# A change to a kernel

A Trainium2 kernel in Tile. Each change is traced through the code before it is run; then its result is given, and at the end why.

## The inputs

From the reference program:

~~~python
D_MODEL = 1024
BATCH = 1
SEQ = 1024
DEPTH = 1
DEC_BATCH = 8
DEC_SEQ = 8
PAST_LEN = 256
PAGE_SIZE = 128
GDN_HEADS = 4
GDN_DK = 128
GDN_DV = 128
GDN_QKV = GDN_HEADS * (2 * GDN_DK + GDN_DV)
CONV_W = 4
GDN_CHUNK = 64
NSA_HEADS = 8
NSA_KV_HEADS = 2
NSA_HD = 64
NSA_REP = NSA_HEADS // NSA_KV_HEADS
CMP_LEN = 32
CMP_STRIDE = 16
SEL_BLOCK = 64
N_SEL = 16
WINDOW = 512
Q_BLOCK = 128
SAMPLE_Q_BLOCK = 1
NSA_KV_W = 2 * NSA_KV_HEADS * NSA_HD
MIX_W = GDN_HEADS * GDN_DV + NSA_HEADS * NSA_HD
D_FF = (8 * D_MODEL + 3 * 256 - 1) // (3 * 256) * 256
IN_SIZES = (GDN_QKV, GDN_HEADS, GDN_HEADS, GDN_HEADS * GDN_DV,
            NSA_HEADS * NSA_HD, NSA_KV_W, NSA_KV_W, NSA_KV_W, 3 * NSA_HEADS)
IN_SPLITS = tuple(int(s) for s in np.cumsum(IN_SIZES)[:-1])
N_IN = sum(IN_SIZES)
NEG_INF = -1e30
FORCE_BONUS = 1e4
EPS = 1e-6
kernel_name = "hybrid_gdn_nsa_decode_step"
~~~

The reference program's inputs, by name, type and shape:

~~~text
x_prompt: float32 [1, 1024, 1024]
x_sample: float32 [8, 8, 1024]
cache_cmp_kv: float32 [1, 20, 128, 2, 2, 64]
cache_slc_kv: float32 [1, 20, 128, 2, 2, 64]
page_table: int32 [8, 2]
cache_win_kv: float32 [1, 8, 256, 2, 2, 64]
state_gdn: float32 [1, 8, 4, 128, 128]
state_conv: float32 [1, 8, 3, 1536]
norm_mix: float32 [1, 1024]
w_in: float32 [1, 1024, 3360]
conv_w: float32 [1, 4, 1536]
gdn_a_log: float32 [1, 4]
gdn_dt_bias: float32 [1, 4]
gdn_norm: float32 [1, 128]
nsa_cmp_w: float32 [1, 32, 2, 64, 64]
nsa_cmp_pe: float32 [1, 32, 2, 64]
nsa_norm: float32 [1, 64]
w_out: float32 [1, 1024, 1024]
norm_ffn: float32 [1, 1024]
w_ffn_in: float32 [1, 1024, 5632]
w_ffn_out: float32 [1, 2816, 1024]
norm_final: float32 [1024]
~~~

## The kernel

This version passes the check below. Parts that the changes do not touch are left out, as marked.

~~~python
from contextlib import ExitStack
import concourse.bass as bass
import concourse.tile as tile
from concourse import mybir
from concourse._compat import with_exitstack
from concourse.masks import make_identity
F32 = mybir.dt.float32
F32R = mybir.dt.float32r
I32 = mybir.dt.int32
BF16 = mybir.dt.bfloat16
AF = mybir.ActivationFunctionType
OP = mybir.AluOpType
PSUM = bass.MemoryType.PSUM
DRAM = bass.MemoryType.DRAM
D = 1024
# ... lines 16 to 31 left out
class Piece:
    def __init__(self, name, t0, nt, samples):
# ... lines 34 to 37 left out
        self.sub = self.n // k
        self.subs = [(i * self.sub, self.sub) for i in range(k)]
        self.tiles = [(t, i * 128, 128) for i, t in enumerate(range(t0, t0 + nt))]
        if samples:
            self.tiles.append((8, self.np, NS))
class Filler:
    def __init__(self):
        self.gens, self.left, self.on = [], 0.0, False
    def add(self, gen):
        self.gens.append(gen)
        return gen
    def run(self, us):
        self.left += us
        while self.left > 0 and self.gens:
            self._step()
        self.left = min(self.left, 0.0)
    def drain(self, gen=None):
        while self.gens and (gen is None or gen in self.gens):
            self._step()
    def _step(self):
        self.on = True
        try:
            self.left -= next(self.gens[0])
        except StopIteration:
            self.gens.pop(0)
        self.on = False
class TwoPools:
    EARLY = ("sc", "B", "D", "A", "ia", "ix", "ixT", "itmp", "xz", "egs", "E0", "kn0", "vb0", "am0", "aT0", "qd0")
    def __init__(self, early):
        self.early, self.late = early, None
    def tile(self, shape, dtype, name, tag=None, bufs=1):
        return (self.early if tag in self.EARLY else self.late).tile(shape, dtype, name=name, tag=tag or name, bufs=bufs)
# ... lines 70 to 73 left out
def hybrid_step(ctx, tc, I, O, NA=4):
    nc = tc.nc
    A = Piece("a", 0, NA, False)
    B = Piece("b", NA, 8 - NA, True)
# ... lines 78 to 81 left out
    wpool = ctx.enter_context(tc.tile_pool(name="wpool", bufs=1))
    small = ctx.enter_context(tc.tile_pool(name="small", bufs=1))
    psum = ctx.enter_context(tc.tile_pool(name="psum", bufs=1, space=PSUM))
    ctx.enter_context(nc.allow_low_precision("exact hi/lo parts of float32 operands"))
    ctx.enter_context(nc.allow_non_contiguous_dma("small strided loads"))
    fl = Filler()
    def mm(*a, **k):
        if fl.on:
# ... lines 90 to 94 left out
    fill = fl.run
# ... lines 96 to 109 left out
    def rsqrt(out, ss, scale, eps, n, tag="rs"):
        t = small.tile([128, 16], F32, name="rs_t", tag=tag, bufs=4)
# ... lines 112 to 147 left out
    def x_rows(t, c0=0, c1=D):
        if t < 8:
            return I["x_prompt"][0, t * 128:(t + 1) * 128, c0:c1]
        return I["x_sample"].rearrange("s t c -> (s t) c")[:, c0:c1]
    def sumsq(src, ss, m, width):
        scr = small.tile([128, width], F32, name="sq", tag=f"sq{width}", bufs=1)
        nc.scalar.activation(scr[0:m], src, AF.Square, accum_out=ss)
    def norm(xt, m, gb, out, dump, ss=None):
        if ss is None:
            ss = small.tile([128, 1], F32, name="n_ss", tag="n_ss", bufs=4)
            nc.scalar.activation(dump[0:m], xt[0:m], AF.Square, accum_out=ss[0:m])
        r = small.tile([128, 1], F32, name="n_r", tag="n_r", bufs=4)
# ... lines 160 to 162 left out
    def parts_T(out, m, hi, lo, c0, ps=pd, st=None):
        for q in range(2):
            if ps is pf:
# ... lines 166 to 171 left out
            split(hi[:, 4 * q:4 * q + 4, c0:c0 + m], lo[:, 4 * q:4 * q + 4, c0:c0 + m], v)
        if st is not None and m == NS:
            beside(st, hi[:, :, c0:c0 + m], lo[:, :, c0:c0 + m])
# ... lines 175 to 178 left out
    def make_hT(P, pool, xpool, dpool, tag, bufs):
# ... lines 180 to 183 left out
        for t, c0, m in P.tiles:
            xt = xpool.tile([128, D], F32, name="xt", tag=tag, bufs=bufs)
            nc.sync.dma_start(xt[0:m], x_rows(t))
            dump = dpool.tile([128, D], BF16, name="dump", tag="dump", bufs=1)
            norm(xt, m, gb0[0], xt, dump)
            ready.append((xt, m, hi, lo, c0, pf if P is B else pd, st))
            parts_T(*ready.pop(0))
        return hi, lo, st
    def right(name):
        return tc.alloc_tile_pool(name=name, bufs=1, side="right", reuse_waits="tile")
    hb, ha, hs = right("hb"), right("ha"), right("hs")
    gb0 = []
    x0 = tc.alloc_tile_pool(name="x0", bufs=1, reuse_waits="tile")
    def first_rows():
        hi = ha.tile([128, 8, A.n], F32R, name="hT", tag="hT", bufs=1)
        lo = ha.tile([128, 8, A.n], F32R, name="lT", tag="lT", bufs=1)
        xs = [x0.tile([128, D], F32, name="xt", tag=f"x{i}", bufs=1) for i in range(A.nt)]
        nc.sync.dma_start(xs[0], x_rows(A.t0))
# ... lines 202 to 206 left out
        for i in range(4):
            raws.append(load_raw([(I["w_in"][0, 256 * i:256 * i + 256, C_SLC:C_SLC + 256], 0)], 2, 256, "wt", x0, f"w{i}"))
            if i:
                nc.sync.dma_start(xs[i], x_rows(A.t0 + i))
        gb = small.tile([128, D], F32, name="gb", tag="gb", bufs=1)
        gb0.append(gb)
# ... lines 213 to 217 left out
        def norm_in(i):
            dump = x0.tile([128, D], BF16, name="dump", tag="dump", bufs=1)
            return norm(xs[i], 128, gb, xs[i], dump)
        def cols(i):
            parts_T(xs[i], 128, hi, lo, 128 * i, pm)
        def selection(i):
# ... lines 224 to 230 left out
            o = (A.t0 + i) * 128
# ... lines 232 to 249 left out
    after = tc.issue_after(last.ins if hasattr(last, "ins") else last)
# ... lines 251 to 323 left out
    for i in range(2):
        cw_row = small.tile([4, 768], F32, name="cw_row", tag="xn", bufs=2)
# ... lines 326 to 349 left out
    kvm = tc.alloc_tile_pool(name="kvm", bufs=1)
# ... lines 351 to 361 left out
    gg, dcs, eds, egs, bes = (kvm.tile([128, 9, 4], F32, name=n) for n in ("gg", "dcs", "eds", "egs", "bes"))
# ... lines 363 to 380 left out
    def in_proj(P, hT, pool, pool1):
        hi, lo, st_ = hT
        w_in = I["w_in"][0]
        def feature(c0, evac):
            w = [load_w([(w_in[512 * k:512 * k + 512, c0:c0 + 128], 0)], 4, 128, "wi") for k in range(2)]
            for s0, ns in P.subs:
                acc = pd()
                for k in range(8):
                    wh, wl = w[k // 4]
                    mm3(acc[:, 0:ns], wh[:, k % 4], wl[:, k % 4], hi[:, k, s0:s0 + ns], lo[:, k, s0:s0 + ns],
                        k == 0, k == 7)
                    if k == 7:
                        evac(s0, ns, acc)
                    yield pe_us(3 * ns)
        def token(parts, n, evac):
            w = [load_w([(w_in[256 * k:256 * k + 256, c0:c0 + m], c) for c0, m, c in parts], 2, n, "wt")
                 for k in range(4)]
            for t, c0, m in P.tiles:
                acc = pd()
                for k in range(8):
# ... lines 401 to 403 left out
                    else:
                        rows(acc, n, hi[:, k, c0:c0 + m], lo[:, k, c0:c0 + m], wh[:, k % 2], wl[:, k % 2],
                             k == 0, k == 7)
                    if k == 7:
# ... lines 408 to 412 left out
                        evac(t, c0, m, acc)
                    yield pe_us((2 if m == NS else 3) * n)
        def evac_small(t, c0, m, acc):
# ... lines 416 to 434 left out
        def part1():
            yield from token([(C_WIN, 256, 0), (C_NG, 24, 256), (C_BA, 8, 280)], 288, evac_small)
            nx = 3 + P.np + (11 * NSEQ if P.samples else 0)
            ny = nx - 3
            for f in range(12):
# ... lines 440 to 444 left out
                def evac(s0, ns, acc, xp=xp, xs=xs):
                    npr = min(ns, P.np - s0)
                    nc.scalar.activation(xp[:, 3 + s0:3 + s0 + npr], acc[:, 0:npr], AF.Copy)
# ... lines 448 to 450 left out
                yield from feature(C_QKV + 128 * f, evac)
# ... lines 452 to 460 left out
                th = xp[:, 0:ny]
                nc.scalar.activation(th, y, AF.Tanh)
                nc.vector.scalar_tensor_tensor(y, th, 1.0, y, op0=OP.add, op1=OP.mult)
# ... lines 464 to 469 left out
            for q in range(2):
                def evac(t, c0, m, acc, q=q):
                    th = pool1.tile([128, 256], F32, name="gth", tag="gth", bufs=2)
                    nc.scalar.activation(th[0:m], acc[0:m, 0:256], AF.Tanh, scale=0.5)
                    nc.vector.tensor_scalar(th[0:m], th[0:m], 0.5, 0.5, op0=OP.mult, op1=OP.add)
                    nc.vector.tensor_tensor(th[0:m], acc[0:m, 0:256], th[0:m], op=OP.mult)
                    nc.sync.dma_start(gs_d[row0(t):row0(t) + m, 256 * q:256 * q + 256], th[0:m])
                yield from token([(C_GATE + 256 * q, 256, 0)], 256, evac)
        def part2():
            if P is B:
                yield from token([(C_SLC, 256, 0)], 256, lambda t, c0, m, acc: kv_evac("s", t, m, acc))
            def cmp_evac(t, c0, m, acc):
# ... lines 482 to 486 left out
            yield from token([(C_CMP, 256, 0)], 256, cmp_evac)
            for f in range(4):
                qt = pool.tile([128, P.n], F32, name="qt", tag="y", bufs=2)
                def evac(s0, ns, acc, qt=qt, f=f):
                    nc.scalar.activation(qt[:, s0:s0 + ns], acc[:, 0:ns], AF.Copy, scale=qsc[:, f:f + 1])
                yield from feature(C_NQ + 128 * f, evac)
# ... lines 493 to 509 left out
    def token_scalars(P):
# ... lines 511 to 513 left out
        def tmp(w, name):
            return small.tile([128, 5, w], F32, name=name, tag=name, bufs=1)[:, 0:n]
# ... lines 516 to 539 left out
        nc.vector.tensor_tensor(gg[:, t0:t1], z, bc(nega[:, None, :], [128, n, 4]), op=OP.mult)
        for a, b, m, U, same in ((t0, min(t1, 8), 128, umr, bc(ones, [128, 128])), (8, t1, NS, um_sr, same_s)):
            if a < b:
                w = 4 * (b - a)
                p = pm(name="pdc")
                g = gg[0:m, a:b].rearrange("p t h -> p (t h)")
# ... lines 546 to 551 left out
                dT = small.tile([32, 128], F32, name="dT", tag="sq128", bufs=1)
# ... lines 553 to 573 left out
    def u4(pool, name, bufs=1, p=128, n=512, tag=None):
# ... lines 575 to 578 left out
    def gdn_G(gp, t, m):
# ... lines 580 to 582 left out
        for i in (1, 0, 2):
            x = gp.tile([128, 4, 128], F32, name="sc", tag="sc" if i else "B", bufs=2 if i else 1)
            nc.sync.dma_start(x[:, :, 0:m], sT_d[4 * i:4 * i + 4, :, row0(t):row0(t) + m].rearrange("f p t -> p f t"))
            sc.append(x)
# ... lines 587 to 595 left out
        pwT = u4(gp, "pwT", tag="A")
# ... lines 597 to 601 left out
        ss = small.tile([128, 8], F32, name="ss", tag="ss8", bufs=2)
        kn, vb = (u4(gp, n, tag=f"{n}{par}") for n in ("kn", "vb"))
        for i, (x, dst) in enumerate(((kr, kn), (qT, None), (vr, vb))):
# ... lines 605 to 611 left out
            if dst is not None:
                nc.scalar.activation(dst[0:m], p[0:m], AF.Copy)
        r = small.tile([128, 8], F32, name="r8", tag="r8", bufs=2)
        rsqrt(r[0:m], ss[0:m], 1.0, EPS, 8)
        br = small.tile([128, 8], F32, name="br", tag="br", bufs=2)
# ... lines 617 to 633 left out
        be = small.tile([128, 4], F32, name="be", tag="be", bufs=4)
        nc.vector.tensor_tensor(be[0:m], bes[0:m, t], br[0:m, 4:8], op=OP.mult)
        nc.vector.tensor_tensor(h4(vb, m), h4(vb, m), bc(br[0:m, 0:4, None], [m, 4, 128]), op=OP.mult)
        rq = small.tile([128, 8], F32, name="rq", tag="rq", bufs=4)
# ... lines 638 to 732 left out
    def gdn_out(gp, t, m, po, rq):
        gs = u4(gp, "gs", tag="gs")
        nc.sync.dma_start(gs[0:m], gs_d[row0(t):row0(t) + m])
        ss = small.tile([128, 4], F32, name="oss", tag="oss", bufs=2)
# ... lines 737 to 739 left out
        r = small.tile([128, 4], F32, name="orr", tag="orr", bufs=2)
        rsqrt(r[0:m], ss[0:m], 1.0 / 128, EPS, 4)
        nc.vector.tensor_tensor(r[0:m], r[0:m], rq[0:m, 0:4], op=OP.mult)
        on = u4(gp, "on", tag="nw")
# ... lines 744 to 783 left out
    def gdn_sample(gp, R, xz):
# ... lines 785 to 787 left out
        def state(s):
            x = gp.tile([128, 4, 128], F32, name="Ss", tag=("B", "E0", "E1")[s % 3])
# ... lines 790 to 800 left out
        wq = gp.tile([128, 4, NSEQ, 2, TS], F32, name="wq", tag="A", bufs=1)
# ... lines 802 to 824 left out
        vn = u4(gp, "vn", tag="A")
# ... lines 826 to 851 left out
    def gdn_start(pool, tiles):
        gp = TwoPools(pool)
        t, c0, m = tiles[0]
        R = gdn_G(gp, t, m)
        return gp, (R, gdn_blocks(gp, R))
    def gdn(name, tiles, start):
        nonlocal gz, Zf_s
        gp, before = start
# ... lines 860 to 872 left out
        for t, c0, m in tiles[1:]:
# ... lines 874 to 894 left out
    def compress_prompt(pool, n0, n):
        cwt = load_cmpw(pool, "cmpw")
        s0 = n0 // 8 * 8
        cmpT = pool.tile([128, 2, 8, 2, n0 + n + 1 - s0], F32, name="cmpT", tag="cmpT", bufs=1)
        for t in range(s0 // 8, (n0 + n + 1) // 8):
            st = pool.tile([128, 256], F32, name="cst", tag="cst", bufs=2)
            nc.sync.dma_start(st, kv_rows("c", t).rearrange("t c g d -> t (c g d)"))
            cmp_T(st, cmpT, 8 * t - s0)
# ... lines 903 to 910 left out
        compress(cwt, cmpT, n0 - s0, n, evac)
# ... lines 912 to 962 left out
    def pieces(nt, front):
        k = -(-(front + 128 * nt) // 512)
        out, c = [], 0
        for i in range(k):
            w = 128 * (nt // k + (1 if i >= k - nt % k else 0)) + (front if i == 0 else 0)
            out.append((c, w))
# ... lines 969 to 993 left out
    def attention(tiles, name, after=None):
        ap_ = tc.alloc_tile_pool(name="ap" + name, bufs=1, reuse_waits="tile")
        t_end = tiles[-1][0] + 1
        for g in range(2):
# ... lines 998 to 1007 left out
            for t, c0, m in tiles:
                attend(ap_, g, t, KV)
                if after is not None and (g, t) == EARLY_AT:
                    after()
        ap_.release()
    def attend(ap_, g, t, KV):
# ... lines 1014 to 1023 left out
        sums4 = small.tile([128, 4, 3], F32, name="sums", tag="sums", bufs=2)
        branches = [("s", 0, t + 1, ramp, 896 - 128 * t), ("w", w0 * 128, t + 1 - w0, wramp, 512 - 128 * (t - w0))]
        for hp in range(2):
            pt = {}
            for j in range(2):
# ... lines 1029 to 1031 left out
                mx = small.tile([128, 8], F32, name="mx", tag="mx", bufs=3)
# ... lines 1033 to 1061 left out
                nm = small.tile([128, 3], F32, name="nm", tag="nm", bufs=3)
                co = small.tile([128, 2], F32, name="co", tag="co", bufs=3)
# ... lines 1064 to 1079 left out
            for br, k0, nt, base, b0 in branches:
                for i in range(nt):
                    jobs.append((br, i, 128, KV[br][1][:, k0 // 128 + i].rearrange("p e d -> p (e d)")))
            acc = pacc()
            groups, i = [], 0
            while i < len(jobs):
                k = 2 if jobs[i][0] != "c" else 1
                groups.append(jobs[i:i + k])
# ... lines 1088 to 1095 left out
            for gi, two in enumerate(groups):
# ... lines 1097 to 1111 left out
                ready.append((gi, ph, pl))
# ... lines 1113 to 1128 left out
        f = small.tile([128, 4], F32, name="fsel", tag="fsel", bufs=2)
# ... lines 1130 to 1134 left out
    def nsa_out(pool, t, m, osb, h0, nh):
# ... lines 1136 to 1138 left out
        ss = small.tile([128, 8], F32, name="ss8", tag="ss8n", bufs=2)
        nc.vector.tensor_reduce(ss[0:m, 0:nh], sq[0:m].rearrange("p (h d) -> p h d", h=nh), axis=mybir.AxisListType.X,
                                op=OP.add)
        r = small.tile([128, 8], F32, name="r8n", tag="r8n", bufs=2)
# ... lines 1143 to 1147 left out
    def sample_attention(sp):
# ... lines 1149 to 1210 left out
        for a in range(4):
# ... lines 1212 to 1232 left out
                        nc.tensor.transpose(pk[:, 256 * s + 128 * i:256 * s + 128 * i + 128],
                                            kv[br, s, i][:, 0:128], ident)
                kT = sp.tile([128, 512], F32, name="skT", tag="skT", bufs=SB)
                nc.scalar.activation(kT, pk, AF.Copy)
                fill(0.6)
                p = pm(name="sps")
                for s in range(2):
                    nc.tensor.matmul(p[:, 0:256], qpad[:, 2 * a + s], kT[:, 256 * s:256 * s + 256],
                                     start=s == 0, stop=s == 1)
                for s in range(2):
                    nc.tensor.matmul(p[:, 256:320], qpad[:, 2 * a + s], KnT[br], start=s == 0, stop=s == 1)
                st = sp.tile([128, 384], F32, name="sst" + br, tag="sst" + br, bufs=SB)
                nc.gpsimd.memset(st[:, 320:384], 0.0)
                nc.vector.tensor_tensor_reduce(out=st[:, 0:256], in0=p[:, 0:256], in1=base if br == "s" else wbase,
                                               scale=1.0, scalar=NEG,
                                               op0=OP.add, op1=OP.max, accum_out=mx[:, 2 * bi:2 * bi + 1])
                nc.vector.tensor_tensor_reduce(out=st[:, 256:320], in0=p[:, 256:320],
                                               in1=nbase[:, a].rearrange("p s t -> p (s t)"), scale=1.0,
                                               scalar=mx[:, 2 * bi:2 * bi + 1], op0=OP.add, op1=OP.max,
                                               accum_out=mx[:, 2 * bi + 1:2 * bi + 2])
                sc[br] = (st, mx[:, 2 * bi + 1:2 * bi + 2], bi)
            fill(0.6)
            p = pm(name="sps")
            for s in range(2):
                nc.tensor.matmul(p[:, 0:128], qpad[:, 2 * a + s], ckT_s, start=s == 0, stop=s == 1)
            st = sp.tile([128, 128], F32, name="sstc", tag="sstc", bufs=SB)
            nc.vector.tensor_tensor_reduce(out=st, in0=p[:, 0:128], in1=cbase[:, a].rearrange("p s n -> p (s n)"),
                                           scale=1.0, scalar=NEG, op0=OP.add, op1=OP.max, accum_out=mx[:, 0:1])
            sc["c"] = (st, mx[:, 0:1], 0)
            for br in "csw":
                st, cur, bi = sc[br]
                nc.vector.tensor_tensor(nm[:, bi:bi + 1], cur, nslope, op=OP.mult)
                e = st if br == "c" else st[:, 0:320]
                nc.scalar.activation(e, e, AF.Exp, scale=slope, bias=nm[:, bi:bi + 1], accum_out=sums[:, bi:bi + 1])
            co = sp.tile([128, 3], F32, name="sco", tag="sco", bufs=SB)
            nc.vector.reciprocal(co, sums)
            nc.vector.tensor_tensor(co, co, gcol[:, a], op=OP.mult)
            pT = {}
            for br in "csw":
                st, cur, bi = sc[br]
                nc.vector.tensor_scalar(st, st, co[:, bi:bi + 1], None, op0=OP.mult)
                fill(0.8)
                pp = pm(name="spp")
                if br == "c":
                    nc.tensor.transpose(pp[:, 0:128], st, ident)
                    t_ = sp.tile([128, 128], F32, name="spTc", tag="spTc", bufs=SB)
                    nc.scalar.activation(t_, pp[:, 0:128], AF.Copy)
                else:
                    for i in range(3):
                        nc.tensor.transpose(pp[:, 128 * i:128 * i + 128], st[:, 128 * i:128 * i + 128], ident)
                    t_ = sp.tile([128, 384], F32, name="spT" + br, tag="spT" + br, bufs=SB)
                    nc.scalar.activation(t_[:, 0:256], pp[:, 0:256], AF.Copy)
                    nc.vector.tensor_copy(t_[:, 256:384], pp[:, 256:384])
                pT[br] = t_
            fill(0.8)
            for s in range(2):
                o = oacc[:, (2 * a + s) * 64:(2 * a + s) * 64 + 64]
                mms = [(cv_s, pT["c"][:, 64 * s:64 * s + 64])]
                for br in "sw":
                    for i in range(2):
                        mms.append((kv[br, s, i][:, 128:256], pT[br][:, 128 * i + 64 * s:128 * i + 64 * s + 64]))
                    mms.append((Vn[br][:, 128:256], pT[br][:, 256 + 64 * s:256 + 64 * s + 64]))
                for i, (l, r) in enumerate(mms):
                    nc.tensor.matmul(o, l, r, start=i == 0, stop=i == len(mms) - 1)
        oT = sp.tile([128, 8, NS], F32, name="soT", tag="soT", bufs=1)
        nc.scalar.activation(oT.rearrange("p h (s t) -> p h s t", t=TS),
                             oacc.rearrange("p (s h t) -> p h s t", s=NSEQ, h=8), AF.Copy)
        osb = sp.tile([128, 512], F32, name="sosb", tag="sosb", bufs=1)
        for g in range(2):
            po = pm(name="spo")
            for r in range(4):
                nc.tensor.transpose(po[0:NS, 64 * r:64 * r + 64], oT[64 * g:64 * g + 64, 4 * g + r],
                                    ident[64 * g:64 * g + 64, 64 * g:64 * g + 64])
            nc.scalar.activation(osb[0:NS, 256 * g:256 * g + 256], po[0:NS, 0:256], AF.Copy)
        nsa_out(sp, 8, NS, osb, 0, 8)
    def dense(P, side):
        n = P.n
        psd = pd
        def pool_(nm, sd=side):
            return tc.alloc_tile_pool(name=nm + P.name, bufs=1, side=sd, reuse_waits="tile")
# ... lines 1313 to 1319 stand in the diff
        for t, c0, m in P.tiles:
            for q in range(2):
                mt = (gp_ if P is A else lp_).tile([128, 512], F32, name="mt", tag="gh" if q else "gl", bufs=5 if P is A else 2)
                nc.sync.dma_start(mt[0:m], mix_d[row0(t):row0(t) + m, 512 * q:512 * q + 512])
                gcol = gdn_gcol if q == 0 else nsa_gcol
                pt = (psd if P is A else pf)(name="pt")
                for k in range(4):
                    tp(pt[:, k * m:k * m + m], mt[0:m, 128 * k:128 * k + 128],
                                        ident[0:m, 0:m])
                v = pt[:, 0:4 * m].rearrange("p (k m) -> p k m", k=4)
                h_ = mh[:, 4 * q:4 * q + 4, c0:c0 + m]
                l_ = ml[:, 4 * q:4 * q + 4, c0:c0 + m]
                nc.scalar.activation(h_, v, AF.Copy, scale=gcol)
                nc.vector.scalar_tensor_tensor(l_, v, gcol, h_.bitcast(F32), op0=OP.mult, op1=OP.subtract)
                if m == NS and q == 1:
                    beside(ms, mh[:, :, c0:c0 + m], ml[:, :, c0:c0 + m])
                yield pe_us(8 * m)
        x1 = {}
        def add_rows(t, m, cs, acc):
            n = cs.stop - cs.start
            nc.vector.tensor_tensor(x1[t][0:m, cs], acc[0:m, 0:n], x1[t][0:m, cs], op=OP.add)
            if m == NS:
                nc.vector.tensor_tensor(x1[t][0:m, cs], acc[m:2 * m, 0:n], x1[t][0:m, cs], op=OP.add)
        ss4 = small.tile([128, 5, 4], F32, name="f_ss4", tag="f_ss4", bufs=1)
        def squares(t, m, i, q, cs, dump):
            nc.scalar.activation(dump, x1[t][0:m, cs], AF.Square, accum_out=ss4[0:m, i, q:q + 1])
        def total(m, i, n):
            s1 = small.tile([128, 1], F32, name="f_s", tag="n_ss", bufs=4)
            nc.vector.tensor_reduce(s1[0:m], ss4[0:m, i, 0:n], axis=mybir.AxisListType.X, op=OP.add)
            return s1
        for t, c0, m in P.tiles:
            x1[t] = xp_.tile([128, D], F32, name=f"x1{t}", tag=f"x1{t}", bufs=1)
            nc.sync.dma_start(x1[t][0:m], x_rows(t))
        for q, kh in ((q, kh) for q in range(2) for kh in range(2)):
            cs = slice(512 * q, 512 * q + 512)
            w = [load_w([(I["w_out"][0, 128 * k:128 * k + 128, cs], 0)], 1, 512, "wo") for k in range(4 * kh, 4 * kh + 4)]
            for t, c0, m in P.tiles:
                acc = psd("acc_o")
                for i in range(4):
                    wh, wl = (x[:, 0] for x in w[i])
                    k = 4 * kh + i
                    if m == NS:
                        rows_s(acc, 512, ms[:, k], wh, wl, i == 0, i == 3)
                    else:
                        rows(acc, 512, mh[:, k, c0:c0 + m], ml[:, k, c0:c0 + m], wh, wl, i == 0, i == 3)
# ... lines 1365 to 1372 stand in the diff
        hl = mp_.tile([128, 8, n], F32R, name="hl", tag="ml", bufs=1)
        hs_ = mp_.tile([128, 8, 2 * NS], F32R, name="hs_", tag="ms", bufs=1) if P.samples else None
        def norms(c0_, c1_):
            for t, c0, m in P.tiles:
# ... lines 1377 to 1382 stand in the diff
            y = ys[i // 2][0:m, i % 2] if i < 4 else ys[1][0:m, 2]
            squares(t, m, i, q, cs, y[:, cs])
            if q == 0:
                return
            r = small.tile([128, 1], F32, name="f_r", tag="n_r", bufs=4)
            s1 = total(m, i, 2)
            rsqrt(r[0:m], s1[0:m], 1.0 / D, EPS, 1, "rsd")
            nc.vector.scalar_tensor_tensor(y, x1[t][0:m], r[0:m], gf[0:m], op0=OP.mult, op1=OP.mult)
            dst = O["y_p"][0, t * 128:(t + 1) * 128] if t < 8 else O["y_s"].rearrange("s t c -> (s t) c")
            nc.sync.dma_start(dst, y)
# ... lines 1393 to 1398 stand in the diff
            for f in range(f0, f0 + nf):
                gh = gp_.tile([128, n], F32R, name="gh", tag="gh", bufs=5)
                gl = gp_.tile([128, n], F32R, name="gl", tag="gl", bufs=5)
                gs = gp_.tile([128, 2 * NS], F32R, name="gs", tag="gs", bufs=5) if P.samples else None
                wg = [load_w([(w1[512 * k:512 * k + 512, 128 * f:128 * f + 128], 0)], 4, 128, "wg") for k in range(2)]
# ... lines 1404 to 1410 stand in the diff
                        acc = psd("acc_f")
                        for k in range(8):
                            wh, wl = w[k // 4]
                            mm3(acc[:, 0:ns], wh[:, k % 4], wl[:, k % 4], hh[:, k, s0:s0 + ns], hl[:, k, s0:s0 + ns],
                                k == 0, k == 7)
                            if k < 7:
                                yield pe_us(3 * ns)
                        ac.append(acc)
                        if w is wg:
                            yield pe_us(3 * ns)
                    th = gp_.tile([128, P.sub], F32, name="th", tag="th", bufs=2)[:, 0:ns]
                    nc.scalar.activation(th, ac[0][:, 0:ns], AF.Tanh, scale=0.5)
                    nc.vector.scalar_tensor_tensor(th, th, 1.0, ac[0][:, 0:ns], op0=OP.add, op1=OP.mult)
                    nc.vector.scalar_tensor_tensor(th, th, 0.5, ac[1][:, 0:ns], op0=OP.mult, op1=OP.mult)
                    split(gh[:, s0:s0 + ns], gl[:, s0:s0 + ns], th)
                    if P.samples and s0 + ns == n:
                        beside(gs, gh[:, P.np:n], gl[:, P.np:n])
                    yield pe_us(3 * ns)
                gts.append((gh, gl, gs))
            if final:
                gf = bcast_row(I["norm_final"], "gf", small, "gb")
                ys = [mp_.tile([128, k, D], F32, name="ys", tag=g, bufs=1) for k, g in ((2, "mh"), (3, "ml"))]
            def load(q):
# ... lines 1434 to 1439 stand in the diff
                t, c0, m = tile_
                cs = slice(512 * q, 512 * q + 512)
                if final:
                    w = ws[q]
                elif c0 == 0:
                    w = load(q)
                acc = psd("acc_d")
                for i in range(nf):
                    wh, wl = (x[:, 0] for x in w[i])
                    gh, gl, gs = gts[i]
                    if m == NS:
                        rows_s(acc, 512, gs, wh, wl, i == 0, i == nf - 1)
                    else:
                        rows(acc, 512, gh[:, c0:c0 + m], gl[:, c0:c0 + m], wh, wl, i == 0, i == nf - 1)
                    if i == nf - 1:
                        add_rows(t, m, cs, acc)
                        if final:
                            finish(t, m, c0 // 128, q, cs)
                    yield pe_us(1024 if m == NS else 1536)
        gp_.release()
        mp_.release()
        xp_.release()
        if P is B:
            lp_.release()
    def conv_states():
        pst = pd(name="pst")
        for i in range(2):
            srows = small.tile([24, 768], F32, name="srows", tag="xn", bufs=2)
            nc.sync.dma_start(srows, I["state_conv"][0, :, :, 768 * i:768 * i + 768].rearrange("s j c -> (s j) c"))
            for f in range(6):
                c = 24 * (6 * i + f)
                tp(pst[:, c:c + 24], srows[:, 128 * f:128 * f + 128], ident[0:24, 0:24])
        nc.vector.tensor_copy(stT, pst[:, 0:288].rearrange("p (f j) -> p f j", f=12))
    def conv_out(pool):
        for i in range(3):
            cno = pool.tile([27, 512], F32, name="cno", tag="y", bufs=2)
            p = pd(name="pcn")
            for f in range(4 * i, 4 * i + 4):
                tp(p[0:27, 128 * (f % 4):128 * (f % 4) + 128], cn[:, f], ident)
            nc.scalar.activation(cno, p[0:27], AF.Copy)
            c = slice(512 * i, 512 * i + 512)
            nc.sync.dma_start(O["conv_p"][0, 0, :, c], cno[0:3])
            nc.sync.dma_start(O["conv_s"][0, :, :, c].rearrange("s j c -> (s j) c"), cno[3:27])
    def with_pool(name, f, *a):
        pool = tc.alloc_tile_pool(name=name, bufs=1, reuse_waits="tile")
        f(pool, *a)
        pool.release()
    stT = consts.tile([128, 12, 24], F32, name="stT")
    pidx = page_index()
    a1, a2 = in_proj(A, hT, ha, hs)
    for _ in a1:
        pass
    fl.add(a2)
    hT = make_hT(B, hb, small, hs, "xn", 2)
    hs.release()
    with_pool("cpa", compress_sample)
    token_scalars(A)
    def project_b():
        ha.release()
        conv_states()
        ib = right("ib")
        b1, b2 = in_proj(B, hT, ib, ib)
        yield from b1
        def rest():
            conv_out(ib)
            for i, us in enumerate(b2):
                yield us
                if i == HOLD:
                    break
            def rest2():
                yield from b2
                ib.release()
# ... lines 1512 to 1518 stand in the diff
    with_pool("cpp", compress_prompt, 0, 8 * NA - 1)
    geb = tc.alloc_tile_pool(name="geb", bufs=1, reuse_waits="tile")
    start = []
    def start_b():
        fl.drain(pb)
        token_scalars(B)
        start.append(gdn_start(geb, B.tiles))
    attention(A.tiles, "a", start_b)
    fl.drain()
    fl.add(later[0])
    nc.gpsimd.dma_start(sm_d, gates[0:NS, 8])
    da = dense(A, "right")
    fl.add(da)
    gdn("b", B.tiles, start[0])
    nc.gpsimd.dma_start(O["gdn_p"][0, 0].rearrange("h k v -> k h v"), S[0])
    for s in range(NSEQ):
        nc.gpsimd.dma_start(O["win_s"][0, s, 0:248], I["cache_win"][0, s, 8:256])
    while len(fl.gens) > 1:
        fl._step()
# ... lines 1538 to 1544 stand in the diff
_INS = [("x_prompt", "x_prompt"), ("x_sample", "x_sample"), ("cache_cmp", "cache_cmp_kv"), ("cache_slc", "cache_slc_kv"),
        ("page_table", "page_table"), ("cache_win", "cache_win_kv"), ("state_gdn", "state_gdn"),
        ("state_conv", "state_conv"), ("norm_mix", "norm_mix"), ("w_in", "w_in"), ("conv_w", "conv_w"),
        ("gdn_a_log", "gdn_a_log"), ("gdn_dt_bias", "gdn_dt_bias"), ("gdn_norm", "gdn_norm"), ("cmp_w", "nsa_cmp_w"),
        ("cmp_pe", "nsa_cmp_pe"), ("nsa_norm", "nsa_norm"), ("w_out", "w_out"), ("norm_ffn", "norm_ffn"),
        ("w_ffn_in", "w_ffn_in"), ("w_ffn_out", "w_ffn_out"), ("norm_final", "norm_final")]
_OUTS = [("y_p", (1, 1024, 1024)), ("y_s", (8, 8, 1024)), ("cmp_p", (1, 1, 1024, 2, 2, 64)),
         ("cmp_s", (1, 8, 8, 2, 2, 64)), ("slc_p", (1, 1, 1024, 2, 2, 64)), ("slc_s", (1, 8, 8, 2, 2, 64)),
         ("win_p", (1, 1, 512, 2, 2, 64)), ("win_s", (1, 8, 256, 2, 2, 64)), ("gdn_p", (1, 1, 4, 128, 128)),
         ("gdn_s", (1, 8, 4, 128, 128)), ("conv_p", (1, 1, 3, 1536)), ("conv_s", (1, 8, 3, 1536))]
def kernel(**inputs):
    import numpy as _np
    import concourse.bacc as _bacc
    from concourse.bass_utils import run_bass_kernel_spmd as _run
    nc = _bacc.Bacc("TRN2", target_bir_lowering=False, num_devices=1)
    arrays, I, O = {}, {}, {}
    for short, name in _INS:
        a = _np.ascontiguousarray(inputs[name])
        arrays[f"in_{short}"] = a
        I[short] = nc.dram_tensor(f"in_{short}", a.shape, mybir.dt.from_np(a.dtype), kind="ExternalInput").ap()
    for short, shape in _OUTS:
        O[short] = nc.dram_tensor(f"out_{short}", shape, F32, kind="ExternalOutput").ap()
    with tile.TileContext(nc) as tc:
        hybrid_step(tc, I, O)
    r = _run(nc, [arrays], core_ids=[0])
    return tuple(r.results[0][f"out_{short}"] for short, _ in _OUTS)
~~~

## The check

Each version is built for the chip and then run in the instruction-level simulator with its race detector on. The run must end, and the outputs must be finite and agree with the reference within bounds. A version can fail by a data race, a semaphore race, a deadlock, NaN or inf, wrong values, a read of memory that it has not written, or a refusal by the build. The simulator fills memory that was never written with NaN and refuses most reads of bytes that still belong to an earlier tile. Tile gives a tile its slot at its first write; tiles of one tag take their slots in the order in which the code first writes them, while other ready work may be reordered; a deadlock over slots is found when the kernel is built.

## Change 1, to the kernel above

~~~diff
--- before.py
+++ after.py
@@ -1313,7 +1313,7 @@
         lp_ = small if P is A else pool_("ld")
         xp_ = pool_("x1")
         mp_ = pool_("mh")
-        gp_ = pool_("gg", "right")
+        gp_ = pool_("gg", "right") if P is A else None
         mh = mp_.tile([128, 8, n], F32R, name="mh", tag="mh", bufs=1)
         ml = mp_.tile([128, 8, n], F32R, name="ml", tag="ml", bufs=1)
         ms = mp_.tile([128, 8, 2 * NS], F32R, name="ms", tag="ms", bufs=1) if P.samples else None
@@ -1365,8 +1365,8 @@
                     if i == 3:
                         add_rows(t, m, cs, acc)
                         if P is B and kh:
-                            th = gp_.tile([128, 2 * P.sub], BF16, name="th", tag="th", bufs=2)
-                            squares(t, m, c0 // 128, q, cs, th[0:m, 0:512])
+                            dump = lp_.tile([128, 512], BF16, name="dump", tag="dump", bufs=1)
+                            squares(t, m, c0 // 128, q, cs, dump[0:m])
                     yield pe_us(1024 if m == NS else 1536)
         gb = bcast_row(I["norm_ffn"], "gb", lp_, "gb")
         hh = mp_.tile([128, 8, n], F32R, name="hh", tag="mh", bufs=1)
@@ -1377,6 +1377,8 @@
                 if c0_ <= c0 < c1_:
                     xn = small.tile([128, D], F32, name="xn", tag="xn", bufs=2)
                     norm(x1[t], m, gb, xn, xn, total(m, c0 // 128, 2) if P is B else None)
+                    if P is B:
+                        fill(3.0)
                     parts_T(xn, m, hh, hl, c0, st=hs_)
                     yield pe_us(16 * m)
         def finish(t, m, i, q, cs):
@@ -1393,6 +1395,10 @@
         w1 = I["w_ffn_in"][0]
         w2 = I["w_ffn_out"][0]
         ys = None
+        if P is B:
+            yield from norms(0, P.sub)
+            fl.drain()
+            gp_ = pool_("gg", "right")
         for f0, nf in FF_CHUNKS:
             gts = []
             final = f0 + nf == NFF
@@ -1404,7 +1410,7 @@
                 wu = [load_w([(w1[512 * k:512 * k + 512, D_FF + 128 * f:D_FF + 128 * f + 128], 0)], 4, 128, "wu")
                       for k in range(2)]
                 for s0, ns in P.subs if f or P is B else ((0, 256), (256, P.n - 256)):
-                    if f == 0:
+                    if f == 0 and (P is A or s0):
                         yield from norms(-(-s0 // 128) * 128, s0 + ns)
                     ac = []
                     for w in (wg, wu):
@@ -1434,6 +1440,9 @@
                 r0 = 128 * f0
                 return [load_w([(w2[r0 + 128 * i:r0 + 128 * i + 128, 512 * q:512 * q + 512], 0)], 1, 512, "wd")
                         for i in range(nf)]
+            if final and P is A:
+                held.append(f0)
+                yield 0.0
             ws = [load(q) for q in range(2)] if final else None
             for q, tile_ in ([(q, x) for x in sorted(P.tiles, key=lambda x: x[2]) for q in range(2)] if final else
                              [(q, x) for q in range(2) for x in P.tiles]):
@@ -1512,7 +1521,7 @@
                 hb.release()
             later.append(rest2())
         fl.add(rest())
-    later = []
+    later, held = [], []
     pb = fl.add(project_b())
     gdn("a", A.tiles, gdn_start(tc.alloc_tile_pool(name="gea", bufs=1, reuse_waits="tile"), A.tiles))
     fl.drain(a2)
@@ -1538,7 +1547,8 @@
     with_pool("cpb", compress_prompt, 8 * NA - 1, 64 - 8 * NA)
     attention(B.tiles[:-1], "b")
     with_pool("sp", sample_attention)
-    fl.drain()
+    while not held:
+        fl._step()
     kvm.release()
     for _ in dense(B, "left"):
         pass
~~~

### Trace

1. The hunks, in order.
- Hunk 1: `gp_` (pool "gg", right side) is allocated at the start of `dense` only for A. For B it starts as None.
- Hunk 2: the scratch of B's `squares` moves from `gp_` tag "th" to `lp_` tag "dump", [128,512] BF16, 1 KiB, bufs=1.
- Hunk 3: B's `norms` calls `fill(3.0)` after each `norm`.
- Hunk 4: before the feed-forward chunks, B runs `norms(0, P.sub)`, then `fl.drain()`, then allocates its "gg" pool on the right.
- Hunk 5: for f == 0, B skips the norms of its first sub-range.
- Hunk 6: A in its final chunk appends to `held` and yields 0.0.
- Hunk 7: `held` is created beside `later`.
- Hunk 8: the full drain before `kvm.release()` becomes `while not held: fl._step()`.

2. Is `gp_` None anywhere B uses it? `mt` is taken from `(gp_ if P is A else lp_)`, and the only printed use in the w_out loop was "th", now replaced. The next uses are `gh`, `gl`, `gs` inside the chunk loop, after `gp_ = pool_("gg", "right")`. No None is reached.

3. The new dump. For a prompt tile, `dump[0:m]` is [128,512], and `x1[t][0:m, cs]` is 512 wide. For the sample tile m is 64 and both have 64 rows. ScalarE writes SBUF in BF16, and the fp32 sum goes to `ss4[0:m, i, q:q+1]`. The shapes agree.

4. Are norms covered once for B? n = 4*128 + 64 = 576. With two subs of 288, the first call takes tile starts 0, 128 and 256. The later call for s0 = 288 begins at -(-288//128)*128 = 384 and ends at 576, so it takes 384 and 512. All five tiles are covered once. The line setting k is left out. Whatever the split, the two bounds follow the same formula as before.

5. Pool stack order. A's pools x1, mh and gg are on the right. B's ld, x1 and mh are on the left, after `kvm.release()`. B's gg goes right only after `fl.drain()` has ended A's generator, whose last lines release `gp_`, `mp_`, `xp_`. The stack discipline holds.

6. Space. A's right side is x1 4*4 = 16 KiB, mh and ml 32 KiB, gg about 24 KiB: 72 KiB. B's left side is x1 20, mh and ml 36, ms 4, ld about 13: 73 KiB. The overlap is about 145 KiB besides consts, small and wpool. Their totals are left out, so a verdict on space cannot be formed.

7. Re-entry of the filler. Dense B runs from the plain `for _ in dense(B, "left")`, so `fill` inside it steps A's generator, not B's own. `_step` sets `fl.on` only around A's step. No generator is entered twice.

8. What of A is left at the hold? In the final chunk, before the hold, A has run `gf = bcast_row(I["norm_final"], "gf", small, "gb")` and named `ys`. Left to run are the `load(q)` calls, all down-projection matmuls of that chunk, `add_rows`, and `finish`. So everything in `finish(A)` is emitted after the hold, in the fills of B's norms or in B's drain.

9. Which tiles do A and B share by tag in `small`? Tag "gb": A's `gf` holds it. B's `gb` is in `lp_`, since for B `lp_` is its own pool. B's `gf` comes in B's final chunk, after A. The write of B's `gf` waits until A's `finish` has read A's `gf`, which is harmless in itself.

10. Tag "f_ss4": `ss4 = small.tile([128, 5, 4], F32, name="f_ss4", tag="f_ss4", bufs=1)`. Each dense call makes one, and both share a single slot. When is each first written? In the w_out loop `squares` runs only under `if P is B and kh`, so A does not write its ss4 there. A's norms pass None and never call `total`. A's first write is therefore `squares(t, m, i, q, cs, y[:, cs])` in `finish`, reached only in the final chunk after the hold.

11. B's first write. With the loop stopped at the hold, dense B runs its mt transposes, then w_out for (q, kh) = (0,0), then (0,1). At (0,1), first tile, i == 3, it calls `squares(t, m, 0, 0, cs, dump[0:m])`. That writes `ss4[0:m, 0, 0:1]` of B. No `fill` is printed between the start of dense B and here. A has written nothing to its own ss4, so B's tile takes the slot first.

12. When does B's ss4 give up the slot? Its accessors are the w_out squares, `total(m, c0 // 128, 2)` in norms, and also B's own `squares` and `total(m, i, 2)` in `finish(B)`. The last is in B's final chunk. The release must follow all of them.

13. A's first write. The first `fill(3.0)` in B's norms, or later fills or the drain, lead A to `finish`, whose `squares` needs the f_ss4 slot. With bufs=1 it waits for the release of B's ss4, hence for `finish(B)`.

14. Can `finish(B)` be scheduled ahead of `finish(A)`? It reads B's `gf` in small "gb", whose slot A's `gf` holds until A's `finish` has read it in `scalar_tensor_tensor(y, x1[t]..., gf[0:m])`. That A operation needs `r`, which comes from `total` over A's ss4, which needs A's squares. So A's squares wait for B's ss4, B's last use of ss4 is tied to B's `finish`, and B's y needs A's `gf` gone.

15. Is that truly closed? The last ss4 access in `finish(B)` is `total`, before the read of gf. For the first tiles of B, `total` needs no gf, but B's squares need `ys` and x1 updated by the down projection. That needs B's gh and gl from the right-hand "gg" pool. At the right end this pool of about 28 KiB covers A's x1 (16 KiB) and part of A's mh. A's x1 is read by A's `finish`. So B's gh and gl wait for A's `finish`, A's `finish` waits for B's ss4, and B's ss4 waits for the down projection from gh and gl. The cycle closes without gf, and reordering cannot break it.

16. Could A have passed the hold before B starts? The hold does not stop `fill` during `attention(B)` and `sample_attention`, and `while not held` then does nothing. If A had finished entirely, there would be no conflict. The full fill budget is in left-out lines. The sample section gives only a few microseconds per `a`, against 22 feature pairs of feed-forward, and a hold placed here would serve nothing if A were already done.

17. PSUM. A's accumulators and B's both rotate through `pd`, outside or inside the filler. At the hold no A accumulator is open, since gts are evacuated.

18. Weighing. The cycle over the single f_ss4 slot follows for every schedule in which A stands at the hold when B starts. Space could fail earlier, but its total cannot be formed. The forecast is a deadlock over slots, found at build.

Verdict before the run: it deadlocks (chance of passing: 17 in 100).

### Result

The version deadlocked.

~~~text
DeadlockException: Deadlock detected!
Tile gf_20194 (needed by I-20195, InstDMACopy from kernel.py::177) is waiting for a slot of tag 'gb' of pool 'small' (bufs=1); all of that tag's slots are held by gf_15427.
Tile f_ss4_7706 (needed by I-16034, InstActivation from kernel.py::1345) is waiting for a slot of tag 'f_ss4' (without tag= or offset=, a tile's tag is its name) of pool 'small' (bufs=1); all of that tag's slots are held by f_ss4_15536.
Tile wgr_16467 (needed by I-16468, InstDMACopy from kernel.py::118) is waiting for a slot of tag 'wr' of pool 'wpool' (bufs=2); all of that tag's slots are held by wur_16338, wur_16344.
Tile wuh_16340 (needed by I-16341, InstActivation from kernel.py::124) is waiting for a slot of tag 'wh' of pool 'wpool' (bufs=6); all of that tag's slots are held by wgh_16141, wgh_16147, wgh_16328, wgh_16334, wuh_16153, wuh_16159.
If the tiles on a line above must be live at the same time, raise bufs= for their tag or give some of them another tag.
  line 1577, in kernel: with tile.TileContext(nc) as tc:
~~~

## Trying a fix

Steps 10 to 13 and 15 found this fault. `f_ss4_7706` is A's `ss4`, needed by A's `squares` at line 1345; `f_ss4_15536` is B's, holding the only slot. B's `gf_20194` waits for A's `gf_15427`, and the `wpool` lines are B's stalled weights.

~~~diff
--- before.py
+++ after.py
@@ -1341,5 +1341,5 @@
             if m == NS:
                 nc.vector.tensor_tensor(x1[t][0:m, cs], acc[m:2 * m, 0:n], x1[t][0:m, cs], op=OP.add)
-        ss4 = small.tile([128, 5, 4], F32, name="f_ss4", tag="f_ss4", bufs=1)
+        ss4 = lp_.tile([128, 5, 4], F32, name="f_ss4", tag="f_ss4", bufs=1)
         def squares(t, m, i, q, cs, dump):
             nc.scalar.activation(dump, x1[t][0:m, cs], AF.Square, accum_out=ss4[0:m, i, q:q + 1])
~~~

`lp_` is `small` for A and B's own left pool for B, so the two `ss4` tiles no longer share a slot. A's `finish` can run, which frees A's `gf` and the memory under B's right-hand pool. B's pool grows by 80 bytes per partition before padding, only during its dense phase. A space limit, or a second fault in the overlap of A's last chunk with B's norms, remains possible but less likely. Chance of passing: 82 in 100.

The patched version passed the check.

The run confirms that separate storage for the two `ss4` tiles ends the deadlock; the patched version was not run on a chip. The patch cures the fault and keeps every hunk and the overlap of A's last chunk with B's norms, for 80 bytes per partition in "ld". The memory "under B's right-hand pool" rests partly on left-out lines, and no run tests it alone. `bufs=2` on tag "f_ss4" in `small` would also give the two tiles separate slots; it was not tried.

## Why change 1 failed

The rule, from the message and the code: one slot cannot serve two tiles whose uses interleave so that each waits for the other. In the kernel before the change the same line was safe because `fl.drain()` ran all of A before `dense(B, "left")`, so A's last use of its `ss4` came before B's first write.

On a chip. The build stops while the instructions are being ordered, so no program exists and nothing reaches a chip.

The trace in hindsight. Steps 10 to 13 and 15 decided it, and they hold. Recounted: n = 576, norms at 0, 128, 256 and then 384, 512, given two subs; 22 feed-forward blocks; B's "gg" pool 27,904 bytes against 16 KiB of A's `x1`. Step 16 left open whether A had already finished; the result settles that it had not. Step 6's space doubt is settled by the patched version, which builds. Step 4's split and step 15's placement rest partly on left-out lines; the message does not name the placement.

To carry over. When a change lets a second call of a generator start before the first ends, list every tag that both use in a shared pool and whose `bufs` is less than the number of tiles that can be live at once, and compare the order of first writes with the last use of each tile. With `bufs=1` two live tiles are already too many.
